# A change to a kernel

A Trainium2 kernel in Tile. Each change is traced through the code before it is run; then its result is given, and at the end why.

## The inputs

From the reference program:

~~~python
D_MODEL = 1024
BATCH = 1
SEQ = 1024
DEPTH = 1
HEAD_DIM = 64
GRID_W = 64
NA_HEADS = 8
NA_KH = 8
NA_KW = 16
DIL_CONFIGS = ((128, 1), (512, 4), (2048, 16))
DIL_HEADS_PER_GROUP = 4
DIL_HEADS = DIL_HEADS_PER_GROUP * len(DIL_CONFIGS)
DIL_QBLOCK = 64
ROT_DIM = HEAD_DIM // 4
ROPE_THETA = 500000.0
D_FF = -(-8 * D_MODEL // (3 * 256)) * 256
EPS = 1e-6
NEG_INF = -1e30
WA = NA_HEADS * HEAD_DIM
WB = DIL_HEADS * HEAD_DIM
WB_OUT = DIL_HEADS_PER_GROUP * HEAD_DIM
W_IN = 3 * WA + 3 * WB + 2 * D_MODEL
kernel_name = "hybrid_natten_dilated_gated_encoder"
f32 = jnp.float32
_drawn_inputs = setup_inputs
def setup_inputs(seed: int = 0) -> dict:
    key = jax.random.key(seed)
    ks = jax.random.split(key, 20)
    nrm = lambda k, shape, scale: jax.random.normal(k, shape, f32) * scale
    d = D_MODEL
    return {
        "x": nrm(ks[0], (BATCH, SEQ, d), 1.0),
        "c": nrm(ks[1], (BATCH, d), 1.0),
        "w_ada": nrm(ks[2], (DEPTH, d, 6 * d), 0.5 * d ** -0.5),
        "b_ada": nrm(ks[3], (DEPTH, 6 * d), 0.02),
        "g_norm1": 1.0 + nrm(ks[4], (DEPTH, d), 0.05),
        "g_norm2": 1.0 + nrm(ks[5], (DEPTH, d), 0.05),
        "w_in": nrm(ks[6], (DEPTH, d, W_IN), d ** -0.5),
        "b_gate": nrm(ks[7], (DEPTH, 2 * d), 0.02),
        "g_qa": 1.0 + nrm(ks[8], (DEPTH, HEAD_DIM), 0.05),
        "g_ka": 1.0 + nrm(ks[9], (DEPTH, HEAD_DIM), 0.05),
        "g_qb": 1.0 + nrm(ks[10], (DEPTH, HEAD_DIM), 0.05),
        "g_kb": 1.0 + nrm(ks[11], (DEPTH, HEAD_DIM), 0.05),
        "rpb": nrm(ks[12], (DEPTH, NA_HEADS, 2 * NA_KH - 1, 2 * NA_KW - 1), 0.1),
        "w_proj_a": nrm(ks[13], (DEPTH, WA, d), WA ** -0.5),
        "w_proj_b": nrm(ks[14], (DEPTH, WB_OUT, d), WB_OUT ** -0.5),
        "w_o": nrm(ks[15], (DEPTH, d, d), d ** -0.5),
        "w_ffn_in": nrm(ks[16], (DEPTH, d, 2 * D_FF), d ** -0.5),
        "w_ffn_out": nrm(ks[17], (DEPTH, D_FF, d), D_FF ** -0.5),
    }
def setup_inputs(seed=0):
    import zlib
    import numpy as np
    out = dict(_drawn_inputs(seed))
    spreads = {}
    factors = {'b_ada': 3.36,
     'g_norm1': 8.0,
     'g_norm2': 3.757,
     'b_gate': 8.0,
     'g_qa': 8.0,
     'g_ka': 8.0,
     'g_qb': 8.0,
     'g_kb': 8.0,
     'rpb': 8.0}
    for name, (base, spread) in spreads.items():
        noise = np.random.default_rng([zlib.crc32(name.encode()), seed]).standard_normal(out[name].shape)
        drawn = base * np.exp(spread * noise) if base else spread * noise
        out[name] = __import__('jax').numpy.asarray(drawn.astype(out[name].dtype))
    for name, factor in factors.items():
        out[name] = (out[name] * factor).astype(out[name].dtype)
    return out
~~~

## The kernel

This version passes the check below. Parts that the changes do not touch are left out, as marked.

~~~python
from contextlib import ExitStack
import numpy as np
import concourse.bass as bass
import concourse.tile as tile
from concourse import mybir
from concourse.masks import make_identity
from concourse._compat import with_exitstack
F32 = mybir.dt.float32
F32R = mybir.dt.float32r
AF = mybir.ActivationFunctionType
ALU = mybir.AluOpType
S = 1024
D = 1024
KT = 8
# ... lines 15 to 18 left out
NEG = -1e30
NRAW, NHL = 6, 10
NC, NE, HELD = 7, 13, 6
EARLY = tuple(i for k in range(6) for i in (k, k + HT))
AHEAD, OTURN = 6, {1: 6, 5: 7}
MORD = (3, 4, 5, 6, 7, 2, 0, 1)
MSIG = {0: ((2, 0), (2, 1)), 1: ((0, 0), (0, 1)), 2: ((1, 0), (1, 1))}
MKEEP = {3: 3, 4: 4, 5: 5, 6: 6, 7: 7}
MSLOT = {4: 2, 5: 0, 6: 1}
LATE, NPRE = (3, 4, 5, 6, 7), 12
# ... lines 29 to 34 stand in the diff
@with_exitstack
def hybrid_layer(ctx: ExitStack, tc: tile.TileContext, x, colp, wada1, wada2, bada2, wqkv, wg, wpa, wpb,
                 wo, w1, w2, hgain, ropeg, rope, rbias, bmask, g2r, out):
    nc = tc.nc
    def pool(name, side, **kw):
        return tc.alloc_tile_pool(name=name, bufs=1, side=side, reuse_waits="tile", **kw)
    const = pool("const", "left")
    wp = pool("w", "left")
    ctx.enter_context(tc.manual_schedule(engines={mybir.EngineType.PE}))
    ps = tc.alloc_tile_pool(name="ps", bufs=2, space=bass.MemoryType.PSUM)
# ... lines 45 to 56 left out
    def bank(tag):
        return ps.tile([128, 512], F32, tag=tag, name="ps_" + tag)
# ... lines 59 to 66 left out
    ident = const.tile([128, 128], F32, name="ident")
    make_identity(nc, ident)
# ... lines 69 to 76 left out
    nc.scalar.activation(cact, c_c, AF.Exp, scale=-1.0)
# ... lines 78 to 85 left out
        raw = wp.tile([128, 512], F32, tag="raw", bufs=NRAW, name="raw")
        nc.sync.dma_start(raw[:, :n], src)
        return raw[:, :n]
    def wsplit(r, eng=None):
        n = r.shape[1]
        hi = wp.tile([128, 512], F32R, tag="hi", bufs=NHL, name="whi")
        lo = wp.tile([128, 512], F32R, tag="lo", bufs=NHL, name="wlo")
        nc.scalar.activation(hi[:, :n], r, AF.Copy)
# ... lines 94 to 97 left out
    def rstd(p, n, width, ss, tag):
# ... lines 99 to 101 left out
        nc.scalar.activation(y, ss, AF.Ln, scale=1.0 / n, bias=eps)
        nc.vector.tensor_scalar(v, ss, 1.0 / n, EPS, op0=ALU.mult, op1=ALU.add)
        nc.scalar.activation(y, y, AF.Exp, scale=-0.5)
        nc.vector.tensor_mul(z, y, v)
        nc.vector.scalar_tensor_tensor(z, z, -0.5, y, op0=ALU.mult, op1=ALU.mult)
        nc.vector.scalar_tensor_tensor(y, z, 1.5, y, op0=ALU.add, op1=ALU.mult)
        return y
    PASS = ((0, 0), (0, 1), (1, 0))
    h1p = pool("h1", "left")
    hT = [h1p.tile([128, KT, S], F32R, name="hT0")]
    xp_ = pool("xin", "left")
    ap_ = pool("attn", "right")
    wide = [128, S]
# ... lines 115 to 129 stand in the diff
    xts = []
    for t in range(8):
        xt = xp_.tile([128, S], F32, name=f"xt{t}")
        nc.sync.dma_start(xt, x[t * 128:(t + 1) * 128, :])
        xts.append(xt)
    wblk = {}
    def load_block(k):
        wblk[k] = [landing().rearrange("p (k n) -> p k n", k=4) for _ in range(2)]
        for hf in range(2):
# ... lines 139 to 142 left out
    def start_load(k):
        if k < KT:
            load_block(k)
            raw0.append(unit_load(0, k))
    for k in range(3):
        start_load(k)
    pw = bank("t")
    for i in range(WARM):
        nc.tensor.transpose(pw[:, :128], ident, ident)
    ss2, xr, xd, xp = {}, {}, {}, {}
    def x_squares(t):
        p, i = divmod(t, 2)
        if i == 0:
            ss2[p] = ap_.tile([128, 2], F32, tag="ss2", bufs=2, name="ss2")
        acc, junk = ss2[p][:, i:i + 1], hT[0][:, t, :]
        if XSQ[t] == "a":
            nc.scalar.activation(junk, xts[t], AF.Square, accum_out=acc)
        else:
            nc.vector.tensor_tensor_reduce(junk, xts[t], xts[t], 1.0, 0.0, ALU.mult, ALU.add, acc)
    def x_rstd(p):
        v, y, z = (ap_.tile([128, 2], F32, tag=f"xs{i}", bufs=2, name=f"xs{i}") for i in range(3))
        nc.scalar.activation(y, ss2[p], AF.Ln, scale=1.0 / D, bias=eps)
        nc.vector.tensor_scalar(v, ss2[p], 1.0 / D, EPS, op0=ALU.mult, op1=ALU.add)
        nc.scalar.activation(y, y, AF.Exp, scale=-0.5)
# ... lines 167 to 170 left out
    def x_scale(t):
        r = xr[t // 2][:, t % 2:t % 2 + 1]
        if XSC[t] == "d":
            xd[t] = ap_.tile([128, 128], F32, tag="stg", bufs=3, name="xd")
            nc.vector.tensor_scalar(xd[t], ident, r, None, op0=ALU.mult)
        else:
            nc.vector.tensor_scalar(xts[t], xts[t], r, None, op0=ALU.mult)
    def x_turn(t):
        for g in range(2):
            pt = xp[t, g] = bank("dvs"[t % 3])
            for i in range(4):
                src, dst = xts[t][:, (g * 4 + i) * 128:(g * 4 + i + 1) * 128], pt[:, i * 128:(i + 1) * 128]
                if XSC[t] == "d":
                    nc.tensor.matmul(dst, src, xd[t], start=True, stop=True)
                else:
                    nc.tensor.transpose(dst, src, ident)
    def x_evac(t, gs=(0, 1)):
        for g in gs:
            dst = yT[g][:, :, t * 128:(t + 1) * 128]
            src = xp[t, g].rearrange("p (k q) -> p k q", k=4)
            if XE[t][g] == "v":
                nc.vector.tensor_copy(dst, src)
            else:
                nc.scalar.activation(dst, src, AF.Copy)
    UNITS = [(0, 0), (0, 1), (1, 0), (1, 1), (2, 0), (2, 1), (3, 0), (3, 1), (3, 2), (3, 3)]
    def tok(part, k, t):
        return hT[part][:, k, t * 128:(t + 1) * 128]
    rtab = []
    def rope_tab():
        cs = ap_.tile([128, 4, 64], F32, tag="qn", bufs=5, name="cs").rearrange("p h (a b) -> p (h a) b", b=32)
        nc.sync.dma_start(cs, rope)
        tb = ap_.tile([128, 8, 2, 2, 16], F32, tag="rtab", bufs=1, name="rtab")
        for qk in range(2):
            for f in range(2):
                nc.gpsimd.tensor_tensor(tb[:, :, f, qk, :], cs[:, :, f * 16:f * 16 + 16],
                                        rg[:, qk, f, None, :].to_broadcast([128, 8, 16]), op=ALU.mult)
        return tb
    rg = const.tile([128, 2, 2, 16], F32, name="rg")
    nc.sync.dma_start(rg, ropeg)
    bm = ap_.tile([128, 512], F32, tag="bm", bufs=1, name="bmask")
    nc.sync.dma_start(bm, bmask)
    ada_state = {"i": 0}
    ada_acc = {}
    def ada_row(c):
        pm = bank("t")
        nc.tensor.matmul(pm[0:1, :], ones, ada_acc[c], start=True, stop=True)
        row = wp.tile([1, 512], F32, tag="raw", bufs=NRAW, name="row")
        br = wp.tile([1, 512], F32, tag="raw", bufs=NRAW, name="brow")
# ... lines 219 to 221 left out
    def ada_step():
# ... lines 223 to 229 left out
        if kk % 2 == 0:
            ada_acc["w"] = big("wa2", [128, 2, 512])
            nc.sync.dma_start(ada_acc["w"], wada2[c, :, kk:kk + 2, :])
        wa = ada_acc["w"][:, kk % 2, :]
        if kk == 0:
            ada_acc[c] = ap_.tile([128, 512], F32, tag="acc2", bufs=1, name="acc2")
# ... lines 236 to 239 left out
    class Unit:
        pass
    def proj_chunk(U, t, k):
        if k == 0:
            U.pd[t] = bank("d" if U.u else "t")
        pd = U.pd[t]
        for i, (a, b) in enumerate(PASS):
            nc.tensor.matmul(pd[:, :384], tok(a, k, t), U.w[k][b][:, :384],
                             start=(k == 0 and i == 0), stop=(k == KT - 1 and i == 2))
    def urgent(off):
        def deco(f):
            def g(*a):
                with tc.high_priority(off):
                    return f(*a)
            return g
        return deco
    @urgent(PP)
    def proj_post(U, t):
        pd = U.pd[t]
        qn = ap_.tile([128, 4, 64], F32, tag="qn", bufs=5, name="qn")
        U.qn[t] = qn
        pq = pd[:, :256].rearrange("p (h d) -> p h d", h=4)
        sq = ap_.tile([128, 256], F32, tag="sq", bufs=1, name="sq")
        nc.scalar.activation(sq, pd[:, :256], AF.Square)
        nc.scalar.activation(qn, pq, AF.Copy)
        ss = ap_.tile([128, 4], F32, tag="ss4", bufs=2, name="ss4")
        nc.vector.tensor_reduce(ss, sq.rearrange("p (h d) -> p h d", h=4), axis=mybir.AxisListType.X, op=ALU.add)
        r = rstd(ap_, 64, 4, ss, "q")
        nc.vector.tensor_tensor(qn, qn, r[:, :, None].to_broadcast([128, 4, 64]), op=ALU.mult)
        if U.kind < 3:
            ra = ap_.tile([128, 4, 16], F32, tag="ra", bufs=2, name="ra")
            rb = ap_.tile([128, 4, 16], F32, tag="rb", bufs=2, name="rb")
            tb = U.tab[:, t]
            v4 = lambda z: z.rearrange("p (a b) c -> p a b c", a=2)
            tv = lambda f, c0, c1: tb[:, f, :, None, c0:c1].to_broadcast([128, 2, 2, c1 - c0])
            nc.gpsimd.tensor_tensor(v4(ra), v4(qn[:, :, 0:16]), tv(0, 0, 16), op=ALU.mult)
            nc.gpsimd.tensor_tensor(v4(rb[:, :, 0:8]), v4(qn[:, :, 8:16]), tv(1, 0, 8), op=ALU.mult)
            nc.gpsimd.tensor_tensor(v4(rb[:, :, 8:16]), v4(qn[:, :, 0:8]), tv(1, 8, 16), op=ALU.mult)
            nc.gpsimd.tensor_tensor(qn[:, :, 0:16], ra, rb, op=ALU.add)
        if U.kind == 0:
            nc.scalar.activation(U.v[:, t, :], pd[:, 256:384], AF.Copy)
        else:
            vs = ap_.tile([128, 128], F32, tag="vs", bufs=2, name="vs")
            nc.scalar.activation(vs, pd[:, 256:384], AF.Copy)
            vd = v_d[U.u - 2]
            nc.sync.dma_start(vd[t * 128:(t + 1) * 128, :], vs)
            if t == 7 and U.kind == 1:
                vv = vd.rearrange("(h i r) d -> h i r d", h=2, r=4)
                uv = U.v.rearrange("p (r h) d -> p h r d", h=2)
                for j in range(2):
                    nc.sync.dma_start(uv[:, j], vv[j])
            elif t == 7 and U.kind == 2:
                nc.sync.dma_start(U.v, vd.rearrange("(i u) d -> i u d", u=8))
            elif t == 7:
                vv = vd.rearrange("(r j c) d -> j c r d", r=16, c=8)
# ... lines 295 to 303 stand in the diff
        ops = []
        for i in range(2):
            hi, lo = U.qk[2 * i], U.qk[2 * i + 1]
            src = pt[:, i * 128:(i + 1) * 128]
            if U.kind == 0:
                hi, lo = hi[:, t * 128:(t + 1) * 128], lo[:, t * 128:(t + 1) * 128]
            elif U.kind < 3:
                n = 4 * U.kind
                c = slice(t * 128 // n, (t + 1) * 128 // n)
                hi, lo = (z.rearrange("p (r i) -> p r i", r=n)[:, :, c] for z in (hi, lo))
                src = src.rearrange("p (i r) -> p r i", r=n)
            else:
                hi, lo = (z.rearrange("p (w r) -> p r w", r=16)[:, 2 * t:2 * t + 2] for z in (hi, lo))
                src = src.rearrange("p (r w) -> p r w", r=2)
            ops.append((hi, lo, src))
        (qh, ql, qs), (kh, kl, ks) = ops
        nc.scalar.activation(qh, qs, AF.Identity, scale=g)
        nc.scalar.activation(kh, ks, AF.Copy)
        nc.vector.scalar_tensor_tensor(ql, qs, g, fview(qh), op0=ALU.mult, op1=ALU.subtract)
        nc.vector.tensor_sub(kl, ks, fview(kh))
    def new_unit(u, w):
        U = Unit()
        U.kind, U.pair = UNITS[u]
        U.u = u
        U.w = w
        U.pd, U.qn = {}, {}
        qk = ap_.tile([128, 4, S], F32R, tag="qk", bufs=2, name="qk")
        U.qk = [qk[:, i, :] for i in range(4)]
        U.v = big("v", [128, 8, 128])
        if U.kind < 3:
            U.tab = rtab[0] if rtab else None
            U.st = ap_.tile([128, 9, 4], F32, tag="st", bufs=2, name="st")
        else:
            U.bias = []
            for h in range(2):
                b = big("rb", [128, 768])
                nc.sync.dma_start(b, rbias[U.pair * 2 + h])
                U.bias.append(b)
        return U
    class Item:
        pass
    def unit_items(U):
        o = u_d[U.kind * 2 + U.pair] if U.kind < 3 else o_d[U.pair]
        res = []
# ... lines 348 to 353 stand in the diff
            for m in range(9):
                if m == 0:
                    mk = bm[:64, 128:256]
                    add(0, 0, 0, 64, 0, 1, (mk, mk), o[:, 0:64])
                elif m == 8:
                    mk = bm[:64, 64:192]
                    add(7, 8, 960, 64, 7, 1, (mk, mk), o[:, 960:1024])
                else:
                    mk = bm[:, 64:320]
                    add(m, m, 128 * m - 64, 128, m - 1, 2, (mk, mk), o[:, 128 * m - 64:128 * m + 64])
        elif U.kind == 1:
# ... lines 365 to 367 left out
        elif U.kind == 2:
# ... lines 369 to 371 left out
        else:
            for t in range(8):
                k0, k1 = max(t - 1, 0), min(t + 1, 7)
                c0 = 512 if t == 0 else (384 if t == 7 else 0)
                nk = (k1 - k0 + 1) * 128
                add(t, t, t * 128, 128, k0, k1 - k0 + 1, [b[:, c0:c0 + nk] for b in U.bias], o[:, t * 128:(t + 1) * 128])
        res[-1][1].last = True
        return res
    def at_scores(I):
        U, nq = I.U, I.nq
        nk = I.nkb * 128
        I.pS = [bank("s") for _ in range(2)]
        for i, (a, b) in enumerate(PASS):
            for h in range(2):
                hs = slice(h * 64, h * 64 + 64)
                nc.tensor.matmul(I.pS[h][:nq, :nk], U.qk[a][hs, I.q0:I.q0 + nq],
                                 U.qk[2 + b][hs, I.kb0 * 128:I.kb0 * 128 + nk], start=(i == 0), stop=(i == 2))
    @urgent(AQ)
    def at_qk(I, h):
# ... lines 391 to 397 stand in the diff
            sx = ap_.tile([128, 3], F32, tag="sx", bufs=4, name="sx")
            nm, sm = sx[:nq, 0:1], sx[:nq, 1:2]
        nc.vector.tensor_tensor_reduce(P[:nq, :nk], pS[:nq, :nk], I.masks[h], -1.0, 3.0e38, ALU.add, ALU.min, nm)
        nc.scalar.activation(P[:nq, :nk], P[:nq, :nk], AF.Exp, scale=-1.0, bias=nm, accum_out=sm)
        if U.kind == 3:
            nc.vector.reciprocal(sx[:nq, 2:3], sm)
            nc.vector.tensor_scalar(P[:nq, :nk], P[:nq, :nk], sx[:nq, 2:3], None, op0=ALU.mult)
    @urgent(AT)
    def at_turn(I, h):
        nq, nkb = I.nq, I.nkb
        P = I.P[h]
# ... lines 409 to 415 stand in the diff
        else:
            nc.scalar.activation(PT[:, :nkb, :nq], src, AF.Copy)
    @urgent(AV)
    def at_pv(I):
        U, nq, nkb = I.U, I.nq, I.nkb
        po = bank("v")
        for i in range(nkb):
            for h in range(2):
                hs = slice(h * 64, h * 64 + 64)
                nc.tensor.matmul(po[hs, :nq], U.v[:, I.kb0 + i, hs], I.PT[h][:, i, :nq],
                                 start=(i == 0), stop=(i == nkb - 1))
        st = ap_.tile([128, 128], F32, tag="stg", bufs=3, name="stg")
        nc.vector.tensor_copy(st[:, :nq], po[:, :nq])
# ... lines 429 to 434 stand in the diff
        c0 = (U.kind * 2 + U.pair) * 4
        sd = stat_d[:, c0:c0 + 4]
        if U.kind == 0:
            nc.sync.dma_start(sd[0:64], U.st[0:64, 0, :])
            nc.sync.dma_start(sd[64:960].rearrange("(m p) c -> p m c", p=128), U.st[:, 1:8, :])
            nc.sync.dma_start(sd[960:1024], U.st[0:64, 8, :])
        elif U.kind == 1:
            v = sd.rearrange("(h p r) c -> r h p c", h=2, r=4)
            for t in range(8):
                nc.sync.dma_start(v[t // 2, t % 2], U.st[:, t, :])
        else:
            nc.sync.dma_start(sd.rearrange("(p t) c -> p t c", t=8), U.st[:, 0:8, :])
    cb = {}
    def combine_stats():
        sa = ap_.tile([128, 8, 3, 2, 4], F32, tag="sa", bufs=1, name="sa")
        nc.sync.dma_start(sa.rearrange("p t g a c -> p t (g a c)"), stat_d.rearrange("(t p) c -> p t c", p=128))
        nM = ap_.tile([128, 8, 2, 2], F32, tag="nM", bufs=1, name="nM")
        fe = ap_.tile([128, 3, 8, 2, 2], F32, tag="fe", bufs=1, name="fe")
        tw = ap_.tile([128, 8, 2, 2], F32, tag="tw", bufs=1, name="tw")
        tot = ap_.tile([128, 8, 2, 2], F32, tag="tot", bufs=1, name="tot")
        nm = [sa[:, :, g, :, 0:2] for g in range(3)]
        sm = [sa[:, :, g, :, 2:4] for g in range(3)]
        nc.vector.tensor_tensor(nM, nm[0], nm[1], op=ALU.min)
        nc.vector.tensor_tensor(nM, nM, nm[2], op=ALU.min)
        for g in range(3):
            nc.vector.tensor_sub(fe[:, g], nM, nm[g])
        nc.scalar.activation(fe, fe, AF.Exp)
        nc.vector.tensor_mul(tot, fe[:, 0], sm[0])
        for g in (1, 2):
            nc.vector.tensor_mul(tw, fe[:, g], sm[g])
# ... lines 465 to 469 left out
    def combine_prep(i):
        pr, g, hf = i // 6, (i % 6) // 2, i % 2
        if g == 0 and hf == 0:
            cb["acc"] = big("oacc")
        ut = wp.tile([128, 512], F32, tag="raw", bufs=NRAW, name="ut")
# ... lines 475 to 478 left out
        elif g == 1:
# ... lines 480 to 486 left out
        fb = wp.tile([128, 4, 2, 64], F32, tag="raw", bufs=NRAW, name="fb")
# ... lines 488 to 491 left out
    def combine_step(i):
        pr, g, hf = i // 6, (i % 6) // 2, i % 2
        fb, ut, uv, acc = cb[i]
        pf = bank("t")
        for j in range(4):
            nc.tensor.transpose(pf[:, j * 128:(j + 1) * 128], fb[:, j].rearrange("p h d -> p (h d)"), ident)
# ... lines 498 to 509 left out
    def mm_set(pb, wsl, src, ksrc, n, ntot, done, hs):
        for j in range(n):
            for i, (a, b) in enumerate(PASS):
                nc.tensor.matmul(pb, wsl[a][:, j * 128:(j + 1) * 128], src[b][:, ksrc + j, hs],
                                 start=(done == 0 and j == 0 and i == 0),
                                 stop=(done + j == ntot - 1 and i == 2))
# ... lines 516 to 518 left out
    def gate_pre(n):
        i, br, hf = n // 4, (n // 2) % 2, n % 2
        hs = slice(hf * 512, hf * 512 + 512)
        st = {}
        def chunk(k):
            if k == 0:
                gate_w(i, br)
                st["p"] = bank("d")
            j, kk = divmod(k, 4)
            for q, (a, b) in enumerate(PASS):
                nc.tensor.matmul(st["p"], gw[i, br][j][a][:, kk * 128:(kk + 1) * 128], hT[b][:, k, hs],
                                 start=(k == 0 and q == 0), stop=(k == 7 and q == 2))
            if k == 7:
                if hf == 0:
                    gsig[i, br] = big("gsig")
                dst = gsig[i, br][:, hs]
                nc.scalar.activation(dst, st["p"], AF.Identity, bias=bg_c[:, 8 * br + i:8 * br + i + 1])
                nc.sync.dma_start(sig_d[i, br][:, hs], dst)
# ... lines 537 to 541 left out
    def gate_mm(pb, w, b, k):
        for q, (x, y) in enumerate(PASS):
# ... lines 544 to 549 left out
    def t_piece(m, part):
        kk, pc = divmod(m, 2)
        if part == 0:
            tpc[m] = [big("tp", [128, 4, 256], F32R) for _ in range(2)]
        hi, lo = tpc[m]
        y = fview(lo)
        if part == 0:
            for c in range(2):
                cs = slice(512 * c + 256 * pc, 512 * c + 256 * pc + 256)
                pin(nc.sync.dma_start(y[:, 2 * c:2 * c + 2], h_d[kk:8:4, :, cs].rearrange("k p c -> p k c")))
        elif part == 1:
# ... lines 561 to 563 left out
            pin(nc.scalar.activation(hi, y, AF.Copy))
        else:
            for a in (0, 2):
                pin(nc.vector.tensor_sub(lo[:, a:a + 2], y[:, a:a + 2], fview(hi[:, a:a + 2])))
            for q, z in enumerate((hi, lo)):
                nc.sync.dma_start(t_d[q, :, :, kk, 256 * pc:256 * pc + 256].rearrange("s p c -> p s c"), fview(z))
    def w1_combos(n, j):
        r = [z[:, 512 * q:512 * q + 512] for z in (big("w1m"), big("w1m")) for q in range(2)]
# ... lines 572 to 577 left out
        for q, z in enumerate((r[3], r[0], r[2], r[1])):
            nc.sync.dma_start(w1_d[n, q], z)
    units = []
    ready = {}
    extra = {}
    w0 = []
    U = new_unit(0, w0)
    units.append(U)
    rowk = {}
    def ada_rows(k):
        if k >= KT:
            return
        pa = bank("t")
        for kk in range(8):
            j = 32 * (kk % 4)
            nc.tensor.matmul(pa[j:j + 32, :256], c32[:, kk, :], wblk[k][kk // 4][:, kk % 4, :],
# ... lines 594 to 600 stand in the diff
    def ada_turn(k):
        ps_m = sck[k] = bank("t")
        for i in range(2):
            nc.tensor.matmul(ps_m[:, i:i + 1], rowk[k][:, i * 128:i * 128 + 128], ones, start=True, stop=True)
    def ada_cols(k):
        ps_m = sck[k]
        sc = sck[k] = ap_.tile([128, 2], F32, tag="sc", bufs=3, name="sc")
        nc.vector.scalar_tensor_tensor(sc[:, 0:1], ps_m[:, 0:1], g1_c[:, k:k + 1], bg1[:, k:k + 1],
                                       op0=ALU.mult, op1=ALU.add)
# ... lines 610 to 614 left out
    def h_parts(k, hfs=(0, 1)):
        for hf in hfs:
            hs = slice(hf * 512, hf * 512 + 512)
            nc.scalar.activation(hT[0][:, k, hs], yT[k // 4][:, k % 4, hs], AF.Copy)
        for hf in hfs:
            hs = slice(hf * 512, hf * 512 + 512)
            nc.vector.tensor_sub(hT[1][:, k, hs], yT[k // 4][:, k % 4, hs], fview(hT[0][:, k, hs]))
        if 1 in hfs:
            nc.scalar.dma_start(h_d[k], yT[k // 4][:, k % 4, :])
    def w_parts(k):
        w0.append(wsplit(raw0[k], nc.vector))
    def start_chunk(k, ts):
        for t in ts:
            for i, (a, b) in enumerate(PASS):
# ... lines 629 to 663 left out
    rowk[0]()
# ... lines 665 to 672 left out
    hT.append(h1l.tile([128, KT, S], F32R, name="hT1"))
# ... lines 674 to 677 left out
    rowk[1]()
# ... lines 679 to 683 left out
    rowk[2]()
# ... lines 685 to 689 left out
    for tg, t in zip(["d", "d", "s", "s", "v", "v"], range(6)):
        U.pd[t] = bank(tg)
    for k in range(KT):
# ... lines 693 to 697 left out
        if k + 3 < KT:
            ada_rows(k + 3)
            rowk[k + 3]()
        if k + 2 < KT:
            w_parts(k + 2)
            h_parts(k + 2)
        start_chunk(k, (3, 4, 5))
        if k == 4:
            rtab.append(rope_tab())
            U.tab = rtab[0]
    region.close()
# ... lines 709 to 714 stand in the diff
        u, t = divmod(n, 8)
        if u < 10:
            if t == 0:
                units.append(new_unit(u, [nextw[u, k] for k in range(KT)]))
            U = units[u]
            chunks = [lambda k=k, U=U, t=t: proj_chunk(U, t, k) for k in range(KT)]
        elif n - 80 < NPRE:
            chunks = gate_pre(n - 80)
        else:
            chunks = []
        if u + 1 < 10:
            for k in ([0, 1, 2, 3, 4, 5, 6, 7] if n == 6 else [t] if u else []):
                raws[u + 1, k] = unit_load(u + 1, k)
            if t == 6:
                for k in range(2):
# ... lines 730 to 751 stand in the diff
        chunk()
# ... lines 753 to 769 stand in the diff
        chunk()
        if n >= 8 and (t != 7 or u > 8) and ada_state["i"] < 65:
            ada_step()
        if 2 <= u < 6 and t < 5:
            if t in (2, 4):
                t_piece(2 * (u - 2) + t // 2 - 1, 2)
            if t in (0, 2):
                t_piece(2 * (u - 2) + t // 2, 0)
            if t in (1, 3):
                t_piece(2 * (u - 2) + t // 2, 1)
# ... lines 780 to 783 left out
        while chunks:
# ... lines 785 to 787 left out
    def gate_first(i, eng):
        for q, nm in enumerate(("w11", "w12")):
            gwt[i, nm] = wsplit(gate_raw(i, q), eng)
    def gate_mixes(i, order):
        r = {q: gate_raw(i, q) for q in (0, 2, 3, 1)}
        s1 = wp.tile([128, 512], F32, tag="raw", bufs=NRAW, name="ws")
# ... lines 794 to 798 left out
        for nm in order:
            gwt[i, nm] = wsplit(z[nm], nc.vector)
# ... lines 801 to 803 left out
    ap_.release()
    sgp = pool("sig", "right")
    ttp = pool("tt", "right")
    sig = {}
    tbg = {"w11": hblk(0, 0), "w12": hblk(1, 0), "x4": hblk(1, 1), "x1": hblk(0, 1)}
    for nm in ("w22", "x3", "x2"):
        tbg[nm] = [ttp.tile([128, 4, 512], F32R, tag="t", bufs=6, name="tg") for _ in range(2)]
    for n, nm in ((3, "x2"), (2, "x3"), (0, "x1"), (1, "w22")):
        for q in range(2):
            nc.sync.dma_start(fview(tbg[nm][q]), t_d[q, n])
# ... lines 814 to 827 left out
    def gate_prod(i, nm, late=False):
        ng[0] += 1
        p = bank("tvds"[ng[0] % 4])
        for k in range(4):
            gate_mm(p, gwt[i, nm], tbg[nm], k)
        c11, c12, c21, c22 = sig[i, 0, 0], sig[i, 0, 1], sig[i, 1, 0], sig[i, 1, 1]
        add = nc.vector.tensor_add
        if nm == "w11":
            nc.scalar.activation(c12, p, AF.Copy)
        elif nm == "w12":
            add(c11, c12, p)
        elif nm == "x4":
            add(c12, c12, p)
        elif nm == "w22":
            if late:
                nc.scalar.activation(c21, p, AF.Copy)
            else:
                add(c21, c21, p)
        elif nm == "x3":
            if late:
                add(c21, c21, p)
                nc.scalar.activation(c22, p, AF.Copy)
            else:
                add(c21, c12, p)
        elif nm == "x2":
# ... lines 853 to 859 left out
    def gate_end(i):
        for br in range(2):
            z = sig[i, br]
            nc.scalar.activation(z, z, AF.Sigmoid, bias=bg_c[:, 8 * br + i:8 * br + i + 1])
# ... lines 864 to 867 left out
    def merge(i):
        merge_w(i)
        wa, wb = mw[i]
        for hf in range(2):
            hs = slice(hf * 512, hf * 512 + 512)
            ppa, ppb = bank("tv"[hf]), bank("ds"[hf])
            for pb, w, prs in ((ppa, wa, (0, 1, 2, 3)), (ppb, wb, (4, 5))):
                for j, pr in enumerate(prs):
                    for q, (a, b) in enumerate(PASS):
                        nc.tensor.matmul(pb, w[a][:, j * 128:(j + 1) * 128], oT[pr][:, b, hs],
# ... lines 878 to 882 left out
            nc.scalar.activation(h2T[0][:, i, hs], m, AF.Copy)
            nc.vector.tensor_sub(h2T[1][:, i, hs], m, fview(h2T[0][:, i, hs]))
    def o_split():
        for pr in (4, 5, 0, 1, 2, 3):
            oT[pr] = ttp.tile([128, 2, S], F32R, tag="t", bufs=6, name="oT")
            for hf in range(2):
                hs = slice(hf * 512, hf * 512 + 512)
                raw = wp.tile([128, 512], F32, tag="raw", bufs=NRAW, name="raw")
                nc.sync.dma_start(raw, o_d[pr][:, hs])
                hi, lo = (oT[pr][:, b, hs] for b in range(2))
# ... lines 893 to 896 left out
                nc.scalar.activation(hi, raw, AF.Copy)
# ... lines 898 to 901 left out
    def wo_keep(k):
        hi, lo = (sgp.tile(wide, F32R, tag="sg", bufs=10, name="wr") for _ in range(2))
        for hf in range(2):
            hs = slice(hf * 512, hf * 512 + 512)
            raw = wo_raw(hf, k)
            nc.scalar.activation(hi[:, hs], raw, AF.Copy)
            nc.gpsimd.tensor_sub(lo[:, hs], raw, fview(hi[:, hs]))
            wow[hf, k] = hi[:, hs], lo[:, hs]
# ... lines 910 to 912 left out
    def firsts(i):
        for nm in ("w11", "w12"):
            gate_prod(i, nm)
# ... lines 916 to 920 left out
    for i in (3, 4):
        gate_first(i + 3, nc.vector)
        for nm in GORD:
            gate_prod(i, nm)
# ... lines 925 to 927 left out
    for nm in GORD:
        gate_prod(5, nm)
# ... lines 930 to 932 left out
    for nm in GLATE:
        for i in (6, 7):
            gate_prod(i, nm, True)
# ... lines 936 to 943 left out
    for n, i in enumerate(MORD):
# ... lines 945 to 947 left out
        for z in MSIG.get(n, ()):
# ... lines 949 to 959 left out
    for nm, off in (("gt1", 0), ("sc2", 2048), ("sh2", 1024)):
        rows[nm] = wop.tile(wide, F32, name=nm)
        nc.sync.dma_start(rows[nm], mod_d[off:off + 1024].rearrange("(o n) -> o n", o=1).to_broadcast([128, 1024]))
# ... lines 963 to 967 left out
    def o_post(t, pbs):
# ... lines 969 to 973 left out
        for hf in range(2):
            hs = slice(hf * 512, hf * 512 + 512)
            nc.vector.tensor_mul(tm[:, hs], pbs[hf], rows["gt1"][:, hs])
        for hf in range(2):
            hs = slice(hf * 512, hf * 512 + 512)
            nc.vector.tensor_add(xt[:, hs], xt[:, hs], tm[:, hs])
            nc.scalar.activation(tm[:, hs], xt[:, hs], AF.Square, accum_out=ss2[:, hf:hf + 1])
# ... lines 981 to 986 left out
    def o_turn(t):
        tm = pend.pop(t)
        for g in range(2):
            pt = bank("t")
            for i in range(4):
                k = g * 4 + i
                nc.tensor.transpose(pt[:, i * 128:(i + 1) * 128], tm[:, k * 128:(k + 1) * 128], ident)
            hi = h2T[0][:, g * 4:g * 4 + 4, t * 128:(t + 1) * 128]
            lo = h2T[1][:, g * 4:g * 4 + 4, t * 128:(t + 1) * 128]
            src = pt.rearrange("p (k q) -> p k q", k=4)
            nc.scalar.activation(hi, src, AF.Copy)
            nc.vector.tensor_sub(lo, src, fview(hi))
    for t in range(8):
        pbs = [bank("dsv"[t % 3]) for _ in range(2)]
        ko = KFIRST if t == 0 else (KLAST if t == 7 else range(KT))
        for n, k in enumerate(ko):
            for hf in range(2):
                for a, b in PASS:
                    nc.tensor.matmul(pbs[hf], h2T[a][:, k, t * 128:(t + 1) * 128], wow[hf, k][b],
                                     start=(n == 0 and (a, b) == PASS[0]), stop=(n == KT - 1 and (a, b) == PASS[2]))
# ... lines 1007 to 1011 left out
    def silu_up(j, hf, a, up):
# ... lines 1013 to 1017 left out
        n = {(0, 0): 0, (1, 0): 1, (1, 1): 2}.get((r, hf))
        if n is not None:
            nc.sync.dma_start(ga_d[n, k], sg)
        if r == 1 and hf == 1:
# ... lines 1022 to 1026 left out
            for n, z in enumerate((a22, a11, a21, a12)):
# ... lines 1028 to 1032 left out
    def t_columns(n):
# ... lines 1034 to 1036 left out
        for i, kc in enumerate(((0, 1), (0, 0), (1, 1), (1, 0))):
# ... lines 1038 to 1045 left out
        for i, z in enumerate((y11, y22, y12, y21)):
            hi, lo = (t[:, :, 128 * n:128 * n + 128] for t in tb[i])
            nc.scalar.activation(hi, z, AF.Copy)
            nc.vector.tensor_sub(lo, z, fview(hi))
    nprod = [-1]
    def prod_bank(tag=None):
        nprod[0] += 1
        return bank(tag or "tvds"[nprod[0] % 4])
    def prod(w, b, tag=None):
        pb = prod_bank(tag)
        for k in range(4):
            for i, (p, q) in enumerate(PASS):
# ... lines 1058 to 1062 left out
    def late_weights(j):
        if j in EARLY[:2]:
            n = EARLY.index(j)
            for nm, src in (("x2", w1_d[n, 1]), ("x3", w1_d[n, 2]), ("x1", w1_d[n, 0]), ("w22", w1[j, :, 12:16, :]),
                            ("x4", w1_d[n, 3])):
                wj[j, nm] = wsplit(wload(src, 512), nc.vector if n == 0 or nm in ("x3", "w22") else None)
            return
        r = {q: wload(w1[j, :, 4 * q:4 * q + 4, :], 512) for q in (0, 2, 3, 1)}
        s1, s2 = (wp.tile([128, 512], F32, tag="raw", bufs=NRAW, name="ws") for _ in range(2))
# ... lines 1072 to 1085 left out
    cs = {}
    def first_prods(j):
        wj[j, "p"] = prod(wj[j, "w11"], blk(0, 0)), prod(wj[j, "w12"], blk(1, 0))
    def first_out(j):
        p1, p2 = wj[j, "p"]
        c11, c12 = cs[j] = [half_tile("e", NE) for _ in range(2)]
        nc.scalar.activation(c12, p1, AF.Copy)
# ... lines 1093 to 1101 left out
    def early_out(j, q, p):
        c = half_tile(*(("c", NC) if j in EARLY[HELD:] else ("e", NE)))
        if q == 0:
            nc.scalar.activation(c, p, AF.Copy)
        else:
            nc.vector.tensor_add(c, cs[j][0], p)
        cs[j] = [c] + cs.get(j, [])
        if q == 1 and j in EARLY[HELD:]:
            for n, z in enumerate(cs.pop(j)):
                nc.sync.dma_start(e_d[EARLY.index(j) - HELD, n], z)
    def first_back(j):
        cs[j] = [half_tile("e", NE) for _ in range(2)]
        for n, z in enumerate(cs[j]):
            nc.sync.dma_start(z, e_d[EARLY.index(j) - HELD, n])
    MIX = ("x2", 1), ("x3", 2), ("x1", 0), ("w22", 3)
    def pair_out(j):
        c11, c12 = cs[j]
        p = (prod(wj[j, nm], tb[n]) for nm, n in MIX)
# ... lines 1120 to 1135 left out
    for n, j in enumerate(EARLY[:AHEAD]):
# ... lines 1137 to 1144 left out
    for n in range(1, 4):
        tps.append(pool(f"t{n}", "right"))
        tb.append([tps[-1].tile([128, 4, 512], F32R, name=f"t{n}{i}") for i in range(2)])
        if n == 1:
            cpl = pool("c", "right")
            tps.append(cpl)
    for j in EARLY[:AHEAD]:
        early_out(j, 0, wj[j, "p"])
    for n, j in enumerate(EARLY):
# ... lines 1154 to 1164 left out
    for n, j in enumerate(EARLY + tuple(i for k in range(len(EARLY) // 2, HT) for i in (k, k + HT))):
# ... lines 1166 to 1169 left out
        elif j not in cs:
# ... lines 1171 to 1183 left out
    def w2_mix(k):
        b = [w2p.tile([128, 512], F32, name=f"m{n}_{k}") for n in range(4)]
# ... lines 1186 to 1194 left out
    LASTK = 3
# ... lines 1196 to 1202 left out
    def prod2(n):
        pb = [bank(("ds", "vt")[n % 2][m // 2]) for m in range(4)]
        last = LASTK if n == 6 else 0
        def mm(k, m, o):
            for i, (a, b) in enumerate(PASS):
                nc.tensor.matmul(pb[m], o[0][a][:, m * 128:(m + 1) * 128], o[1][b],
                                 start=(k == 0 and i == 0), stop=(k == HT - 1 and i == 2))
        for k in range(HT - last):
# ... lines 1211 to 1215 left out
        ops = {k: operands(n, k) for k in range(HT - last, HT)}
# ... lines 1217 to 1220 left out
    def finish(rh, c, z, last=None):
        cs = slice(c * 512, c * 512 + 512)
        for m in range(4):
            t = rh * 4 + m
            xt = fp.tile([128, 512], F32, tag="x2", bufs=4, name="x2")
            nc.sync.dma_start(xt, x2_d[t * 128:(t + 1) * 128, cs])
            nc.vector.tensor_mul(z[m], z[m], gt2[:, cs])
            nc.gpsimd.tensor_add(z[m], z[m], xt)
            if last is None:
                nc.sync.dma_start(out[t * 128:(t + 1) * 128, cs], z[m])
    c11, c12, c21, c22 = (blocks(z) for z in ("c11", "c12", "c21", "c22"))
    add = nc.vector.tensor_add
    p1 = prod2(0)
    for m in range(4):
        nc.scalar.activation(c21[m], p1[m], AF.Copy)
# ... lines 1236 to 1271 left out
def _tables():
# ... lines 1273 to 1289 left out
    for d, j in ((-1, 3), (0, 3), (1, 3), (-1, 7), (0, 3), (1, 0)):
        q, k = j * 8 + qc, (j + d) * 8 + kc
        st = np.clip(q - 8, 0, 48)
        ok = okr & (k >= st) & (k < st + 16)
        co = np.clip(k - q + 15, 0, 30)
        idx.append(np.where(ok, ro * 31 + co, 15 * 31))
    return rope, bm, np.concatenate(idx, 1)
def kernel(**inputs):
    import concourse.bacc as _bacc
# ... lines 1299 to 1301 left out
    v = {n: np.asarray(a) for n, a in inputs.items()}
# ... lines 1303 to 1316 left out
    units = []
    for g in range(3):
        for pr in range(2):
            c0 = 1536 + g * 256 + pr * 128
            units.append([c0, c0 + 768, c0 + 1536])
    for pr in range(4):
        units.append([pr * 128, 512 + pr * 128, 1024 + pr * 128])
    wr = wi.reshape(8, 128, -1)
    a["wqkv"] = np.stack([np.concatenate([wr[:, :, c:c + 128] for c in u], 2).transpose(1, 0, 2) for u in units])
# ... lines 1326 to 1330 left out
    a["w1"] = np.concatenate([panels(w1[:, :FF], 128), panels(w1[:, FF:], 128)], 2)
    a["w2"] = v["w_ffn_out"][0]
    one = np.ones(16, f)
    hg = [v["g_qa"][0], v["g_ka"][0], np.concatenate([one, v["g_qb"][0][16:]]), np.concatenate([one, v["g_kb"][0][16:]])]
    a["hgain"] = np.stack([np.concatenate([z, z]) for z in hg], 1)
    rg = np.stack([np.stack([g[:16], np.concatenate([g[8:16], g[0:8]])]) for g in (v["g_qb"][0], v["g_kb"][0])])
    a["ropeg"] = np.broadcast_to(rg, (128, 2, 2, 16))
    a["rope"] = rope
    pad = np.concatenate([v["rpb"][0].reshape(8, -1), np.full((8, 1), NEG, f)], 1)
# ... lines 1340 to 1346 stand in the diff
        arrays[f"in_{name}_dram"] = z
        args.append(nc.dram_tensor(f"in_{name}_dram", z.shape, _mybir.dt.from_np(z.dtype), kind="ExternalInput").ap())
    for i, (shape, dtype) in enumerate(_OUTS):
        args.append(nc.dram_tensor(f"out_{i}_dram", shape, _mybir.dt.from_np(np.dtype(dtype)),
                                   kind="ExternalOutput").ap().rearrange("b s d -> (b s) d"))
    with _tile.TileContext(nc, schedule_with_timeline_sim=True) as tc:
        hybrid_layer(tc, *args)
    r = _run(nc, [arrays], core_ids=[0])
    return r.results[0]["out_0_dram"]
~~~

## The check

Each version is built for the chip and then run in the instruction-level simulator with its race detector on. The run must end, and the outputs must be finite and agree with the reference within bounds. A version can fail by a data race, a semaphore race, a deadlock, NaN or inf, wrong values, a read of memory that it has not written, or a refusal by the build. The simulator fills memory that was never written with NaN and refuses most reads of bytes that still belong to an earlier tile. Tile gives a tile its slot at its first write; tiles of one tag take their slots in the order in which the code first writes them, while other ready work may be reordered; a deadlock over slots is found when the kernel is built.

## Change 1, to the kernel above

~~~diff
--- before.py
+++ after.py
@@ -29,6 +29,7 @@
 KFIRST, KLAST, OT = (3, 4, 2, 0, 5, 6, 1, 7), (2, 0, 1, 3, 4, 5, 6, 7), 3
 PP, QT, AQ, AT, AV = 100, 0, 0, 0, 0
 WARM = 40
+PAIRED = 58
 XSQ = "avavaaaa"
 XSC = "ddddvvvv"
 XE = ("av", "vv", "aa", "aa", "vv", "aa", "va", "va")
@@ -115,15 +116,15 @@
     c32 = ap_.tile([128, 256], F32, tag="sq", bufs=1, name="c32").rearrange("p (k n) -> p k n", k=8)
     nc.vector.memset(c32, 0.0)
     nc.vector.tensor_copy(c32[:, :, 0], cact)
-    NBIG = 7
+    NBIG, NLAND = 8, 7
     def big(name, shape=None, dtype=F32):
         return ap_.tile(shape or wide, dtype, tag="big", bufs=NBIG, name=name)
     yT = [ap_.tile([128, 4, S], F32, tag="qk", bufs=2, name="yT") for _ in range(2)]
-    land = [big("land") for _ in range(NBIG)]
+    land = [big("land") for _ in range(NLAND)]
     seq = [0]
     def landing():
         seq[0] += 1
-        return land[(seq[0] - 1) % NBIG]
+        return land[(seq[0] - 1) % NLAND]
     region = ExitStack()
     region.enter_context(tc.manual_schedule(engines={mybir.EngineType.Activation, mybir.EngineType.DVE,
                                                      mybir.EngineType.Pool, mybir.EngineType.SP}))
@@ -295,9 +296,10 @@
                 for j in range(8):
                     nc.sync.dma_start(U.v[:, j, :], vv[j])
     @urgent(QT)
-    def qk_turn(U, t, tag="v"):
+    def qk_turn(U, t, tag="v", pt=None):
         qf = U.qn[t].rearrange("p h d -> p (h d)")
-        pt = bank(tag)
+        if pt is None:
+            pt = bank(tag)
         for i in range(2):
             nc.tensor.transpose(pt[:, i * 128:(i + 1) * 128], qf[:, i * 128:(i + 1) * 128], ident)
         g = hg[:, 0:1] if U.kind == 3 else hg[:, 2:3]
@@ -348,6 +350,7 @@
         def add(slot, item, q0, nq, kb0, nkb, masks, dst):
             I = Item()
             I.U, I.item, I.q0, I.nq, I.kb0, I.nkb, I.masks, I.dst = U, item, q0, nq, kb0, nkb, masks, dst
+            I.o = o
             I.P, I.PT, I.last = [None, None], [None, None], False
             res.append((slot, I))
         if U.kind == 0:
@@ -391,7 +394,7 @@
         U, nq = I.U, I.nq
         nk = I.nkb * 128
         pS = I.pS[h]
-        P = I.P[h] = ap_.tile([128, 384], F32, tag="p", bufs=4, name="P")
+        P = I.P[h] = ap_.tile([128, 512], F32, tag="p", bufs=4, name="P")
         if U.kind < 3:
             nm, sm = U.st[:nq, I.item, h:h + 1], U.st[:nq, I.item, 2 + h:3 + h]
         else:
@@ -409,7 +412,7 @@
         pt = bank("t")
         for i in range(nkb):
             nc.tensor.transpose(pt[:, i * 128:i * 128 + nq], P[:nq, i * 128:(i + 1) * 128], ident[:nq, :nq])
-        PT = I.PT[h] = ap_.tile([128, 3, 128], F32, tag="pT", bufs=3, name="PT")
+        PT = I.PT[h] = ap_.tile([128, 4, 128], F32, tag="pT", bufs=4, name="PT")
         src = pt.rearrange("p (b q) -> p b q", q=128)[:, :nkb, :nq]
         if h:
             nc.vector.tensor_copy(PT[:, :nkb, :nq], src)
@@ -429,6 +432,76 @@
         nc.sync.dma_start(I.dst, st[:, :nq])
         if I.last:
             unit_out(U)
+    class Cluster:
+        def __init__(self):
+            self.items, self.keys = [], 0
+        def add(self, I):
+            I.c0 = self.keys
+            self.items.append(I)
+            self.keys += I.nkb * 128
+    def cl_scores(C):
+        C.pS = [bank("s") for _ in range(2)]
+        for I in C.items:
+            U, nq, nk = I.U, I.nq, I.nkb * 128
+            for i, (a, b) in enumerate(PASS):
+                for h in range(2):
+                    hs = slice(h * 64, h * 64 + 64)
+                    nc.tensor.matmul(C.pS[h][:nq, I.c0:I.c0 + nk], U.qk[a][hs, I.q0:I.q0 + nq],
+                                     U.qk[2 + b][hs, I.kb0 * 128:I.kb0 * 128 + nk], start=(i == 0), stop=(i == 2))
+    @urgent(AQ)
+    def cl_qk(C):
+        C.P = [ap_.tile([128, 512], F32, tag="p", bufs=4, name="P") for _ in range(2)]
+        for I in C.items:
+            nq, c = I.nq, slice(I.c0, I.c0 + I.nkb * 128)
+            for h in range(2):
+                nm, sm = I.U.st[:nq, I.item, h:h + 1], I.U.st[:nq, I.item, 2 + h:3 + h]
+                nc.vector.tensor_tensor_reduce(C.P[h][:nq, c], C.pS[h][:nq, c], I.masks[h], -1.0, 3.0e38,
+                                               ALU.add, ALU.min, nm)
+                nc.scalar.activation(C.P[h][:nq, c], C.P[h][:nq, c], AF.Exp, scale=-1.0, bias=nm, accum_out=sm)
+    @urgent(AT)
+    def cl_turn(C):
+        C.PT = []
+        for h in range(2):
+            pt = bank("t")
+            PT = ap_.tile([128, 4, 128], F32, tag="pT", bufs=4, name="PT").rearrange("p b q -> p (b q)")
+            C.PT.append(PT)
+            cuts = []
+            for I in C.items:
+                for i in range(I.nkb):
+                    c = I.c0 + i * 128
+                    nc.tensor.transpose(pt[:, c:c + I.nq], C.P[h][:I.nq, c:c + 128], ident[:I.nq, :I.nq])
+                    if cuts and cuts[-1][1] == c:
+                        cuts[-1][1] = c + I.nq
+                    else:
+                        cuts.append([c, c + I.nq])
+            for a, b in cuts:
+                if h:
+                    nc.vector.tensor_copy(PT[:, a:b], pt[:, a:b])
+                else:
+                    nc.scalar.activation(PT[:, a:b], pt[:, a:b], AF.Copy)
+    @urgent(AV)
+    def cl_pv(C):
+        po = bank("v")
+        n, outs = 0, []
+        for I in C.items:
+            U, nq = I.U, I.nq
+            for i in range(I.nkb):
+                for h in range(2):
+                    hs, c = slice(h * 64, h * 64 + 64), I.c0 + i * 128
+                    nc.tensor.matmul(po[hs, n:n + nq], U.v[:, I.kb0 + i, hs], C.PT[h][:, c:c + nq],
+                                     start=(i == 0), stop=(i == I.nkb - 1))
+            if outs and outs[-1][0] is I.o:
+                outs[-1][3] = n + nq
+            else:
+                outs.append([I.o, I.q0, n, n + nq])
+            n += nq
+        st = ap_.tile([128, 512], F32, tag="stg", bufs=3, name="stg")
+        nc.vector.tensor_copy(st[:, :n], po[:, :n])
+        for o, q0, a, b in outs:
+            nc.sync.dma_start(o[:, q0:q0 + b - a], st[:, a:b])
+        for I in C.items:
+            if I.last:
+                unit_out(I.U)
     def unit_out(U):
         if U.kind == 3:
             return
@@ -594,7 +667,7 @@
                              start=(kk < 4), stop=(kk >= 4))
         start_load(k + 3)
         def copy():
-            rowk[k] = ap_.tile([128, 384], F32, tag="p", bufs=4, name="rowk")[:, :256]
+            rowk[k] = ap_.tile([128, 512], F32, tag="p", bufs=4, name="rowk")[:, :256]
             nc.scalar.activation(rowk[k], pa[:, :256], AF.Copy)
         rowk[k] = copy
     sck = {}
@@ -709,6 +782,7 @@
     for t in range(6):
         proj_post(U, t)
     cur, prev, done = [], [], []
+    waiting = []
     raws = {}
     nextw = {}
     for n in range(6, 92):
@@ -730,22 +804,34 @@
                     nextw[u + 1, k] = wsplit(raws[u + 1, k])
         if t == 2 and 1 <= u <= 10:
             for slot, I in unit_items(units[u - 1]):
-                ready.setdefault(8 * u + 2 + slot, []).append(I)
+                if I.U.kind < 3:
+                    waiting.append(I)
+                else:
+                    ready.setdefault(8 * u + 2 + slot, []).append(I)
         if n == 8 * 7 + 5:
             combine_stats()
         ci = n - (8 * 7 + 7)
         if 0 <= ci < 12:
             combine_prep(ci)
-        done, prev, cur = prev, cur, ready.pop(n, [])
+        if n >= PAIRED:
+            done, prev, cur = prev, cur, ready.pop(n, [])
+        elif n % 2:
+            done, prev, cur = prev, cur, []
+            if waiting:
+                cur = [Cluster()]
+                while waiting and cur[0].keys + waiting[0].nkb * 128 <= 512:
+                    cur[0].add(waiting.pop(0))
+        else:
+            done = []
         def chunk():
             if chunks:
                 chunks.pop(0)()
                 k = 8 - len(chunks)
                 if t == 7 and u + 1 < 10 and k < 8 and k >= 2:
                     nextw[u + 1, k] = wsplit(raws[u + 1, k], nc.vector if k % 2 else None)
-        turns = [(units[0], tt) for tt in {8: (0, 1), 9: (2, 3), 10: (4,), 11: (5,), 12: (6,), 13: (7,)}.get(n, ())]
-        if 10 <= n <= 81:
-            turns.append((units[(n - 2) // 8], (n - 2) % 8))
+        turns = [(units[0], tt) for tt in {8: (0, 1), 9: (2, 3), 11: (4, 5), 13: (6, 7)}.get(n, ())]
+        if PAIRED <= n <= 81 or 9 < n < PAIRED and n % 2:
+            turns += [(units[m // 8], m % 8) for m in ((n - 2,) if n >= PAIRED else (n - 3, n - 2)) if m >= 8]
         chunk()
         chunk()
         chunk()
@@ -753,17 +839,27 @@
         if n < 10:
             while chunks:
                 chunk()
-        for I in cur:
-            at_scores(I)
-            at_qk(I, 0)
-            at_qk(I, 1)
-        for I in done:
-            at_pv(I)
-        for q in turns:
-            qk_turn(*q, "s" if n < 10 else "v")
-        for I in prev:
-            at_turn(I, 0)
-            at_turn(I, 1)
+        if n >= PAIRED or n % 2 or n < 10:
+            for I in cur:
+                if I.__class__ is Cluster:
+                    cl_scores(I)
+                    cl_qk(I)
+                else:
+                    at_scores(I)
+                    at_qk(I, 0)
+                    at_qk(I, 1)
+            for I in done:
+                (cl_pv if I.__class__ is Cluster else at_pv)(I)
+            for j, q in enumerate(turns):
+                if j % 2 == 0:
+                    pq = bank("s" if n < 10 else "v")
+                qk_turn(*q, "v", pq[:, 256 * (j % 2):256 * (j % 2) + 256])
+            for I in prev:
+                if I.__class__ is Cluster:
+                    cl_turn(I)
+                else:
+                    at_turn(I, 0)
+                    at_turn(I, 1)
         chunk()
         chunk()
         chunk()
@@ -1340,7 +1436,7 @@
     a["rbias"] = pad[:, idx]
     a["bmask"] = bm
     a["g2r"] = v["g_norm2"][0].reshape(1, 1024)
-    nc = _bacc.Bacc("TRN2", target_bir_lowering=False, num_devices=1)
+    nc = _bacc.Bacc("TRN2", target_bir_lowering=False, num_devices=1, dynamic_dma_scratch_size=1024)
     arrays, args = {}, []
     for name in _INS:
         z = np.ascontiguousarray(a[name])
~~~

### Trace

1. The diff, in order.
 - `PAIRED = 58`.
 - Tag `big` goes from 7 to 8 slots; landing still uses 7.
 - `qk_turn` may be given a bank half `pt`.
 - Items carry `I.o`.
 - Tag `p` widens to 512 columns. Tag `pT` becomes four [128,4,128] tiles.
 - `Cluster` and `cl_scores`, `cl_qk`, `cl_turn`, `cl_pv` are new: banks s, t, v; tags p, pT; `stg` grows to 512 columns.
 - `rowk` takes the new width of `p`.
 - `waiting` is added, with items of kind < 3 queued there.
 - The attention block and the turns run only on odd n between 10 and 57. Unit 0's turns move from {10: 4, 11: 5, 12: 6, 13: 7} to {11: (4,5), 13: (6,7)}.
 - `dynamic_dma_scratch_size=1024`.

2. SBUF growth per partition: `big` 4096, `p` 4×512 = 2048, `pT` 4×2048 − 3×1536 = 3584, `stg` 3×1536 = 4608. The sum is 14336 bytes. The Trainium skill's SBUF page gives a 16 KiB descriptor carveout. If the new argument sets that size in bytes, 15360 bytes come free, more than the growth. The printed DMAs go out on sync and scalar, and the skill ties the ring to the software path from GpSimd. No space fault follows.

3. Do several items in one score bank destroy each other's sums? `cl_scores` finishes the three passes of one item before the next item's `start=(i == 0)`. The skill's PSUM page says a first matmul clears bits over the bank and written quadrants, not data. The earlier item's columns keep their finished values. The two h groups are in different banks. In `cl_pv` the two h groups interleave in one bank, but on partitions 0-63 and 64-127, which are different quadrants. Closed.

4. Does `cl_turn` copy unwritten bytes? For nq = 64, `cuts` gets [c, c+64], and the next block at c+128 opens a new cut; for nq = 128 the ends meet and merge. Only transposed columns are copied, and `cl_pv` reads `c:c+nq` alone. Closed.

5. Output addressing: kind 0 has dst starts equal to q0 (0, 64, 192, ..., 960), so merging by `o` is contiguous. Kinds 1 and 2 have their `add` lines left out.

6. Packing by hand for kind 0: n=11 takes m0, m1 (384 keys); 13, 15, 17 take pairs (512); 19 takes m8 of unit 0 with m0, m1 of unit 1. Their keys: n=13 needs tiles 0-3, turned at 8 and 9; n=15 needs tiles 3-5, turned at 11; n=17 needs 5-7, turned at 13. Each turn is written earlier in the code than its reader. From n=58 on, the old path runs with `ready.pop(n, [])`.

7. Delayed turns hold `qn` tiles longer, and `qn` keeps `bufs=5`. Does the count still fit? A `qn` tile is freed by its transposes in `qk_turn`, on PE. PE is under `tc.manual_schedule(engines={mybir.EngineType.PE})` for the whole kernel, so its instructions keep code order. `cs` shares the tag, but is dead after the rope table is made.
 - Before n=8: tiles 0-4 of unit 0 hold the five slots, and tile 5 must wait.
 - n=8 turns tiles 0, 1: tiles 5 and 6 get slots.
 - n=9 turns tiles 2, 3: tile 7 and unit 1's tile at n=8 get slots. Live are 4, 5, 6, 7 and n8, which is five.
 - n=10: the old code turned unit 0 tile 4 and tile n−2 = 8 here. The new code turns nothing: 10 is absent from the dictionary, the added turns need `n % 2`, and the block is skipped by `if n >= PAIRED or n % 2 or n < 10`.
 So `qn` for n=9 has no slot until some turn at n=11.

8. Is that only a delay, or does PE need that tile first? Projections of unit 1 use `bank("d" if U.u else "t")`, with the PSUM pool at `bufs=2`. Banks in order: n8 one d, n9 the other, n10 reuses n8's, n11 reuses n9's.
 - n8's bank is freed by `proj_post` for n8, whose `qn` has a slot (step 7). So n10 proceeds.
 - n9's bank is freed only after `nc.scalar.activation(qn, pq, AF.Copy)` for n9, which reads the bank and writes the `qn` tile that has no slot. n10's bank waits for a later `qn` of the same tag, so it cannot go first.
 - At n=11 the code issues `chunk()` several times before the block. The first one is `proj_chunk` with k = 0: it takes bank d and issues matmuls. `qk_turn` for tiles (4,5) and (8,9) stands after them, inside the block.

9. Could the first matmul of n11 be passed by the transposes? That needs PE to leave code order, but the manual schedule over PE never closes in the printed lines. Only `region` (ACT, DVE, Pool, SP) closes. `@urgent(QT)` raises by 0 and concerns priority, which cannot change a manual engine's order.

10. Does the exact call place of `proj_post` in the loop, which is left out, matter? It needs the finished tile (k = 7), so it can come no earlier than the end of trip n; a later call would only lengthen the hold. The wait cycle is then: PE matmul of n11 waits for bank d of n9; that bank waits for the ACT copy into `qn` of n9; that copy waits for one of the slots of 4, 5, 6, 7, n8; each is freed only by transposes behind the n11 matmul on PE.

11. Compare the earlier code at the same point: n=10 frees two slots, n9 and n10 get theirs, and n11 finds its bank free. The cycle comes from the move of the turns from 10 to 11. Later trips fit: before n=13's block, live are 6, 7, n10, n11, n12, five, and n13 needs only n11's bank.

12. Forecast: the arithmetic of the clusters, the bank sharing and the space hold up on the printed lines. The slot cycle at n=11 between `qn` (5 slots) and bank d (2 slots), with PE in code order, does not depend on timing and is met while the kernel is built. A deadlock is the expected first failure; what remains uncertain is how manual order treats these instructions.

Verdict before the run: it deadlocks (chance of passing: 12 in 100).

### Result

The version deadlocked.

~~~text
DeadlockException: Deadlock detected!
Tile whi_1574 (needed by I-1576, InstActivation from kernel.py::94) is waiting for a slot of tag 'hi' of pool 'w' (bufs=10); all of that tag's slots are held by whi_1004, whi_1011, whi_1018, whi_1506, whi_1510, whi_920, whi_924, whi_983, whi_990, whi_997.
Tile raw_1703 (needed by I-1704, InstDMACopy from kernel.py::88) is waiting for a slot of tag 'raw' (without tag= or offset=, a tile's tag is its name) of pool 'w' (bufs=6); all of that tag's slots are held by raw_1182, raw_1235, raw_1336, raw_1389, raw_1504, raw_1565.
Tile qn_1159 (needed by I-1162, InstActivation from kernel.py::265) is waiting for a slot of tag 'qn' (without tag= or offset=, a tile's tag is its name) of pool 'attn' (bufs=5); all of that tag's slots are held by qn_1025, qn_1095, qn_858, qn_881, qn_953.
Tile ps_d_1237 (needed by I-1238, InstMatmult from kernel.py::248) is waiting for a slot of tag 'd' of pool 'ps' (bufs=2); all of that tag's slots are held by ps_d_1120, ps_d_1184.
If the tiles on a line above must be live at the same time, raise bufs= for their tag or give some of them another tag.
  line 1448, in kernel: with _tile.TileContext(nc, schedule_with_timeline_sim=True) as tc:
~~~

## Trying a fix

Steps 7 to 10 found this: qn_1159 is the n=9 tile, its five holders are tiles 4 to 7 and n8's, and ps_d_1237 is n11's bank. The repair must free slots before n=11; turning tiles 4 and 5 at n=9 needs no extra SBUF.

~~~diff
--- before.py
+++ after.py
@@ -830,5 +830,5 @@
                 if t == 7 and u + 1 < 10 and k < 8 and k >= 2:
                     nextw[u + 1, k] = wsplit(raws[u + 1, k], nc.vector if k % 2 else None)
-        turns = [(units[0], tt) for tt in {8: (0, 1), 9: (2, 3), 11: (4, 5), 13: (6, 7)}.get(n, ())]
+        turns = [(units[0], tt) for tt in {8: (0, 1), 9: (2, 3, 4, 5), 13: (6, 7)}.get(n, ())]
         if PAIRED <= n <= 81 or 9 < n < PAIRED and n % 2:
             turns += [(units[m // 8], m % 8) for m in ((n - 2,) if n >= PAIRED else (n - 3, n - 2)) if m >= 8]
~~~

After n=9 the live `qn` tiles are 6, 7, n8, n9 and n10, exactly five, so n11 and n12 find their `d` banks. After n=11 they are 6, 7, n10, n11 and n12, again five. Tile 5 takes a slot freed at n=8, and the four turns at n=9 fit two `s` banks. Space is unchanged. The remaining risk is a later fault over `big`, or in the left-out lines, that the first deadlock hid. Chance of passing: 77 in 100.

The patched version passed the check.

The run confirms that the patched order builds and passes with `bufs=5`; the patched version was not run on a chip. It cures the fault for the check, because the slots are released before trip 11 asks for its bank. It gives up the change's placing of tiles 4 and 5 at 11, so trip 9 now turns four tiles. The odd-trip pairing stays. The try's "must free slots before n=11" is too strict: a sixth `qn` slot would also break this cycle, for 1024 more bytes per partition. The run does not confirm the forecast's slot counts one by one.

## Why change 1 failed

A tile's slot comes free only after its last use, and an engine held to code order cannot run a later release while an earlier instruction waits. The code gives both halves: `qk_turn` is the last use of a `qn` tile, and `tc.manual_schedule(engines={mybir.EngineType.PE})` keeps the transposes behind the `proj_chunk` matmuls written before them.

The earlier kernel had the same `bufs=5`, but its trip 10 turned tile 4 and trip 8's tile, so two slots came free in time.

On a chip. The build stops while the instructions are being ordered, so no program exists and nothing reaches a chip.

The trace in hindsight. The forecast of a deadlock was right, and steps 7 to 10 decided it.

Step 6 is false in "n=13 needs tiles 0-3": m2 and m3 read key tiles 1 to 3. It is also false in "n=15 needs tiles 3-5, turned at 11": tile 3 is turned at 9. Likewise "n=17 needs 5-7, turned at 13" is false for tile 5, which is turned at 11. None of these changes the outcome.

Step 10 rested on the left-out place of the `proj_post` call. Its "no earlier than the end of trip n" is too strong for trips below 10, where `while chunks:` finishes the tile before the block; the cycle does not depend on it. The result settles the doubt in step 12 about manual order for this cycle. The patched version, whose tile sizes and counts are the same, passes and so shows that the total of step 2 fits.

To carry over. When consumers are batched into every second trip, recount the tiles live between two batches against `bufs`, in the start-up trips as well as the later ones, and check whether an in-order engine must first take a bank that waits on the missing slot.
